# A change to a kernel

A Trainium2 kernel in raw Bass for eight cores. Each change is traced through the code before it is run; then its result is given, and at the end why.

## The inputs

From the reference program:

~~~python
D_MODEL = 1024
BATCH = 32
SEQ = 256
DEPTH = 4
DEC_BATCH = 2
DEC_SEQ = 2048
PAST_LEN = 256
GRID_W = 64
N_HEADS = 8
HEAD_DIM = 64
ATTN_WIDTH = N_HEADS * HEAD_DIM
CONV_WIDTH = D_MODEL // 2
CONV_K = 3
D_FF = 4 * D_MODEL
WIN_R = 8
WIN_C = 16
Q_BLOCK = 128
IN_COLS = 3 * ATTN_WIDTH + 3 * CONV_WIDTH + 2 * D_MODEL
SPLIT_POINTS = (ATTN_WIDTH, 2 * ATTN_WIDTH, 3 * ATTN_WIDTH,
                3 * ATTN_WIDTH + CONV_WIDTH, 3 * ATTN_WIDTH + 2 * CONV_WIDTH,
                3 * ATTN_WIDTH + 3 * CONV_WIDTH, 3 * ATTN_WIDTH + 3 * CONV_WIDTH + D_MODEL)
SCALE = HEAD_DIM ** -0.5
ALPHA = (2.0 * DEPTH) ** 0.25
BETA = (8.0 * DEPTH) ** -0.25
LN_EPS = 1e-5
def setup_inputs(seed: int = 0) -> dict:
    key = jax.random.key(seed)
    ks = jax.random.split(key, 32)
    n = jax.random.normal
    f32 = jnp.float32
    d = D_MODEL
    return {
        'x_prompt': n(ks[0], (BATCH, SEQ, d), f32),
        'x_sample': n(ks[1], (DEC_BATCH, DEC_SEQ, d), f32),
        'cache_k': n(ks[2], (DEC_BATCH, DEPTH, N_HEADS, PAST_LEN, HEAD_DIM), f32),
        'cache_v': n(ks[3], (DEC_BATCH, DEPTH, N_HEADS, PAST_LEN, HEAD_DIM), f32),
        'c': n(ks[4], (DEC_BATCH, d), f32),
        'c_ctx': n(ks[5], (d,), f32),
        'w_mod': n(ks[6], (DEPTH, d, 6 * d), f32) * (0.5 * d ** -0.5),
        'b_mod': n(ks[7], (DEPTH, 6 * d), f32) * 0.01,
        'w_in': n(ks[8], (DEPTH, d, IN_COLS), f32) * d ** -0.5,
        'rpb': n(ks[9], (DEPTH, N_HEADS, 2 * WIN_R - 1, 2 * WIN_C - 1), f32) * 0.5,
        'conv_w': n(ks[10], (DEPTH, CONV_K, CONV_WIDTH), f32) * CONV_K ** -0.5,
        'conv_b': n(ks[11], (DEPTH, CONV_WIDTH), f32) * 0.01,
        'w_attn_proj': n(ks[12], (DEPTH, ATTN_WIDTH, d), f32) * ATTN_WIDTH ** -0.5,
        'w_conv_proj': n(ks[13], (DEPTH, CONV_WIDTH, d), f32) * CONV_WIDTH ** -0.5,
        'w_o': n(ks[14], (DEPTH, d, d), f32) * (BETA * d ** -0.5),
        'ln1_g': 1.0 + 0.01 * n(ks[15], (DEPTH, d), f32),
        'ln1_b': 0.01 * n(ks[16], (DEPTH, d), f32),
        'w1': n(ks[17], (DEPTH, d, D_FF), f32) * d ** -0.5,
        'b1': 0.01 * n(ks[18], (DEPTH, D_FF), f32),
        'w2': n(ks[19], (DEPTH, D_FF, d), f32) * (BETA * D_FF ** -0.5),
        'b2': 0.01 * n(ks[20], (DEPTH, d), f32),
        'ln2_g': 1.0 + 0.01 * n(ks[21], (DEPTH, d), f32),
        'ln2_b': 0.01 * n(ks[22], (DEPTH, d), f32),
    }
~~~

## The kernel

This version passes the check below. Parts that the changes do not touch are left out, as marked.

~~~python
import numpy as np
from contextlib import ExitStack
import concourse.bass as bass
import concourse.mybir as mybir
from concourse.bass_utils import run_bass_kernel_spmd
F32 = mybir.dt.float32
BF16 = mybir.dt.bfloat16
AF = mybir.ActivationFunctionType
ALU = mybir.AluOpType
D = 1024
DEPTH = 4
H = 8
HD = 64
# ... lines 14 to 24 left out
TS = (256, 768, 1280, 0, 1792)
TN = (512, 512, 512, 256, 192)
# ... lines 27 to 34 left out
QBLK = 14
UNITS = ("A0", "A1", "A2", "A3", "A4", "A5", "U0", "U1", "U2", "U3", "G0", "G1", "G2", "G3", "G4", "G5", "G6", "B0", "B1", "M0", "M1", "M2")
UNITS_OF = {"k": ("A0", "A1"), "v": ("A4", "A2"), "q": ("A3", "A5"), "u": ("A0", "A1"), "cg": ("A4", "A2"),
            "ga0": ("A0", "A1"), "bg": ("A4", "A2"), "ap0": ("A3",), "ga1": ("B0", "B1"), "ap1": ("A5",),
            "gc0": ("A0", "A1"), "cp0": ("A3",), "gc1": ("A4", "A2"), "cp1": ("A5",), "wo": ("U0", "U1", "U2", "U3")}
W1_UNITS = (("A0", "A1", "A4", "A2"), ("U2", "U3", "G0", "G1"))
MOD_UNITS = ("G6", "M0", "M1", "M2")
# ... lines 42 to 47 stand in the diff
CO = {}
_at = 0
for _n, _w in (("bmod", 192), ("l1g", 32), ("l1b", 32), ("l2g", 32), ("l2b", 32), ("b1", 128), ("b2", 32), ("cw", 48),
               ("cb", 16), ("ctxb", 1), ("cond", 16), ("flag", 8)):
    CO[_n] = _at
    _at += _w
NCONST = _at
class Counts:
# ... lines 56 to 58 left out
    def sig(self, sem, *names, by=1):
        self.reached[sem] = self.reached.get(sem, 0) + by
        for n in names:
            self.events[n] = (sem, self.reached[sem])
        return self.sems[sem], by
    def at(self, *name):
        if self.table is None:
            return self.sems["pe_out"], 1
        sem, value = self.table[name]
        return self.sems[sem], value
class Ring:
# ... lines 70 to 76 left out
    def before(self, *name):
        k = self.place[name] - self.n
        return self.order[k] if k >= 0 else None
class Places:
    def __init__(self):
        self.last, self.had, self.where = {}, {}, {}
        self.turn = 0
    def take(self, places, *name):
        self.where[name] = tuple(places)
        self.had[name] = [self.last[p] for p in places if p in self.last]
        for p in places:
            self.last[p] = name
# ... lines 89 to 97 left out
def tile_steps(l, t):
    if t == 3:
        return [([("k", 0, 0, 256, 0), ("k", 1, 0, 256, 256)], [], 512)]
    n = TN[t]
    if t == 4:
        both = [([("x", 0, 0, n, 0), ("x", 1, 0, n, n)], [], 2 * n)]
        groups = ((0, 1, 2), (3, 4))
    else:
        both = [([("x", c, 0, n, 0)], [], n) for c in range(2)]
# ... lines 107 to 112 left out
    steps = []
    for g in groups:
# ... lines 115 to 129 left out
        steps.append((pieces, masks, off))
    return both + steps
def beats(l):
    steps = []
    for hp in range(4):
        for t in full_tiles(l):
            ts = tile_steps(l, t)
            for n, (pieces, masks, cols) in enumerate(ts):
                steps.append((hp, t, pieces, masks, cols, n == 0, n == len(ts) - 1))
    groups = [(kind, cc, t) for kind in ("u", "cg") for t, _ in z_tiles(l) for cc in range(4)]
    mods = list(range(4, 12)) if l == 0 else []
    units = []
    for n, w in enumerate(groups):
        if n < 4 * len(mods) and n % 4 == 3:
            units += [("mod", 0, mods[n // 4], 0), ("mod", 0, mods[n // 4], 1)]
        units += [w + (0,), w + (1,)]
    share = [3 if b >= 2 and steps[b - 2][5] else 1 for b in range(len(steps))]
    total, upto, between = sum(share), 0, []
    for b in range(len(steps)):
# ... lines 149 to 156 left out
def plan():
    bank, unit = Places(), Places()
    R = {"p": Ring(NPB), "pt": Ring(NPT), "sc": Ring(NSC)}
# ... lines 160 to 172 left out
    def kv(l, t, n, norm):
# ... lines 174 to 185 left out
    for l in range(DEPTH):
        tiles = full_tiles(l)
        last = tiles[-1]
        kvt = kv_tiles(l)
# ... lines 190 to 193 left out
        for n, (t, nk) in enumerate(kvt):
            kv(l, t, nk, full_tiles(l - 1)[-1] if n == 0 and l else None)
        for hp in range(4):
# ... lines 197 to 200 left out
        steps, between = beats(l)
# ... lines 202 to 225 left out
        for half in range(2):
# ... lines 227 to 236 left out
        for half in range(2):
# ... lines 238 to 283 left out
        if l + 1 == DEPTH:
            sums(l, 2, last)
            scratch(l, 2, last)
    return bank, unit, R
def emit(table):
    nc = bass.Bass("TRN2", target_bir_lowering=False)
    def din(name, shape, dt=F32):
        return nc.dram_tensor(name, list(shape), dt, kind="ExternalInput").ap()
    def dout(name, shape):
        return nc.dram_tensor(name, list(shape), F32, kind="ExternalOutput").ap()
    x_d = [din(f"x{t}", [128, 8 * TN[t]]) for t in range(5)]
# ... lines 295 to 306 left out
    y_o = [dout(f"y{t}", [128, 8 * TN[t]]) for t in range(4)]
    kT_o = dout("kT_out", [DEPTH, 512, NOUT])
    v_o = dout("v_out", [DEPTH, NOUT, 512])
    xs_d = [nc.dram_tensor(f"xs{t}", [128, 8 * TN[t]], F32).ap() for t in range(4)]
# ... lines 311 to 315 left out
    GK = sb("GK", [128, 14336], BF16)
# ... lines 317 to 331 left out
    XB = X[:, :].bitcast(BF16)
    SC = [SCR[:, 512 * i:512 * (i + 1)] for i in range(NSC)]
    MS = [X[:, 896 * i:896 * (i + 1)] for i in range(2)]
    EM = [XB[:, at_:at_ + 7168].rearrange("p (h f) -> p h f", h=2) for at_ in (3584, 24576)]
    V = XB[:, 10752:10752 + 13056].rearrange("p (c h f) -> p c h f", c=17, h=4)
    KT = GK[:, 0:8704].rearrange("p (h t) -> p h t", h=4)
# ... lines 338 to 352 left out
    sig, at = C.sig, C.at
    bank, unit, R = plan()
    def ps(*name):
        b = bank.where[name][0]
        return PS[b // 2][:, (b % 2) * 512:(b % 2) * 512 + 512]
# ... lines 358 to 361 left out
    pt = lambda *n: PT[R["pt"].slot(*n)]
    sc = lambda *n: SC[R["sc"].slot(*n)]
    xt = lambda t: X[:, XOFF[t]:XOFF[t] + 8 * TN[t]].rearrange("p (c n) -> p c n", c=8)
    cst = lambda n, i: CST[:, CO[n] + i:CO[n] + i + 1]
    cond = lambda t: 1 if t == 3 else 0
    der = lambda kind, t, c: DER[:, kind, cond(t), c:c + 1]
    tok = lambda t, n=None: slice(TS[t], TS[t] + (n or TN[t]))
    g1v = lambda t, c: GE[:, c, :] if t == 4 else GA[:, c, tok(t)]
    WIN_COLS = {"q": 0, "k": 512, "v": 1024, "u": 1536, "bg": 2048, "cg": 2560, "ga0": 3072, "ga1": 3584, "gc0": 4096, "gc1": 4608}
    def vslot(chunk):
        return (chunk - 2) % 17
# ... lines 373 to 375 left out
        if t == 3:
            return Z[:, cc, shift:shift + 256]
        b = 258 * (1 + 2 * t)
        return Z[:, cc, b:b + 516].rearrange("p (s w) -> p s w", w=258)[:, :, shift:shift + 256]
    def like_z(ap, t):
        return ap.rearrange("p (s w) -> p s w", w=256) if t < 3 else ap
    def tensor_program(e):
        def claim(*name):
            for freed in bank.had[name]:
                e.wait_ge(*at("psg_read", *freed))
        def group(name, n, halves, lhs, rhs, part=None, chunks=None):
            if not part:
                claim(*name)
            nk = 4 * len(halves)
            for kc in range(nk) if part is None else range(4 * part, 4 * part + 4):
                w = wunit(*halves[kc // 4])[:, kc % 4, :]
                if chunks:
                    e.wait_ge(*at(*chunks, kc))
                mm = e.matmul(ps(*name)[:, 0:n], lhsT=lhs(w, kc), rhs=rhs(w, kc), start=(kc == 0), stop=(kc == nk - 1))
            return mm
# ... lines 396 to 398 left out
        def mod_half_group(l, g, half):
            if half == 0:
                for kh in range(2):
                    e.wait_ge(*at("w", "mod", l, g, kh))
                claim("mod", l, g)
            for fl in (2 * half, 2 * half + 1):
                for kc in range(8):
                    mm = e.matmul(ps("mod", l, g)[:, 2 * fl:2 * fl + 2],
                                  lhsT=wunit("mod", l, g, kc // 4)[:, kc % 4, fl * 128:(fl + 1) * 128], rhs=SCB[:, kc, :],
                                  start=(kc == 0), stop=(kc == 7))
            if half:
                mm.then_inc(*sig("pe_out", ("w_read", "mod", l, g, 0), ("w_read", "mod", l, g, 1), ("psg", "mod", l, g)))
        def kv(l, t, n, last, norm):
# ... lines 412 to 417 left out
            for i in range(4):
                mm = group(("k", l, t, i), n, wk, lambda w, kc: w[:, i * 128:(i + 1) * 128], lambda w, kc: HM[:, kc, tok(t, n)],
                           chunks=("h", l, t) if t < 4 and i == 0 else None)
                mm.then_inc(*sig("pe_out", ("psg", "k", l, t, i), *([("w_read",) + w for w in wk] if last and i == 3 else [])))
# ... lines 422 to 425 left out
            for i in range(n // 128):
                mm = group(("v", l, t, i), 512, wv, lambda w, kc: HM[:, kc, TS[t] + i * 128:TS[t] + (i + 1) * 128], lambda w, kc: w)
                mm.then_inc(*sig("pe_out", ("psg", "v", l, t, i),
                                 *([("w_read",) + w for w in wv] if last and i == n // 128 - 1 else [])))
        def q_group(l, hp, t, last):
# ... lines 431 to 433 left out
            mm = group(("q", l, hp, t), TN[t], wq, lambda w, kc: w[:, hp * 128:(hp + 1) * 128], lambda w, kc: HM[:, kc, tok(t)])
            mm.then_inc(*sig("pe_out", ("psg", "q", l, hp, t), *([("w_read",) + w for w in wq] if last else [])))
        def z_group(kind, l, cc, t, n, half, first, last):
            wz = [(kind, l, 0), (kind, l, 1)]
            if first:
                loaded(*wz)
            mm = group((kind, l, cc, t), n, wz, lambda w, kc: w[:, cc * 128:(cc + 1) * 128], lambda w, kc: HM[:, kc, tok(t, n)],
                       half)
            if half:
                mm.then_inc(*sig("pe_out", ("psg", kind, l, cc, t), *([("w_read",) + w for w in wz] if last else [])))
        def attention(l):
            steps, between = beats(l)
            tiles = full_tiles(l)
# ... lines 447 to 460 stand in the diff
                    claim("s", l, b)
                    if first:
                        e.wait_ge(*at("q", l, hp, t))
                    pair = PS[b % 2]
                    for src, idx, q0, q1, off in pieces:
                        for h in range(2):
                            lo, hi = 64 * h, 64 * h + 64
                            if src == "k":
                                lhs = KT[lo:hi, hp, idx * 128:(idx + 1) * 128]
                            else:
                                lhs = KCX[lo:hi, hp, idx * 128:(idx + 1) * 128]
# ... lines 472 to 478 stand in the diff
                    prob = PB[R["p"].slot(l, b - 2)]
                    if first:
                        claim("acc", l, hp, t, 0)
                        claim("acc", l, hp, t, 1)
                    for n, (src, idx, q0, q1, off) in enumerate(pieces):
                        begin, end = first and n == 0, last and n == len(pieces) - 1
                        for part in range(2):
                            for h in range(2):
                                if part:
                                    lhs = ONES[:, 0:64]
                                elif src == "k":
                                    lhs = V[:, vslot(idx), hp, 128 * h:128 * h + 64]
                                else:
                                    lhs = VCX4[:, idx, hp, 128 * h:128 * h + 64]
                                mm = e.matmul(ps("acc", l, hp, t, part)[64 * h:64 * h + 64, q0:q1], lhsT=lhs,
                                              rhs=prob[:, h, off:off + q1 - q0], start=begin, stop=end)
                        if end:
# ... lines 496 to 503 stand in the diff
                for half in range(2):
                    wg = [(f"{gn}{half}", l, 0), (f"{gn}{half}", l, 1)]
                    wp = [(f"{pn}{half}", l, 0)]
                    wb = [("bg", l, 0), ("bg", l, 1)]
                    for t in tiles:
                        n = TN[t]
                        end = t == tiles[-1]
                        for ol in range(4):
                            oc = half * 4 + ol
                            if t == 0 and ol == 0:
                                loaded(*wg)
                            mm = group((gn, l, t, oc), n, wg, lambda w, kc: w[:, ol * 128:(ol + 1) * 128],
                                       lambda w, kc: HM[:, kc, tok(t)])
                            mm.then_inc(*sig("pe_out", ("psg", gn, l, t, oc),
                                             *([("w_read",) + w for w in wg] if end and ol == 3 else [])))
                            if rnd == 0 and half == 1:
                                if t == 0 and ol == 0:
                                    loaded(*wb)
                                mm = group(("bg", l, t, ol), n, wb, lambda w, kc: w[:, ol * 128:(ol + 1) * 128],
                                           lambda w, kc: HM[:, kc, tok(t)])
                                mm.then_inc(*sig("pe_out", ("psg", "bg", l, t, ol),
                                                 *([("w_read",) + w for w in wb] if end and ol == 3 else [])))
                            if t == 0 and ol == 0:
                                loaded(*wp)
                            if half == 0 and ol == 0:
                                e.wait_ge(*(at("attn", l, 3, t) if rnd == 0 else at("bgz", l, t, 3)))
                            mm = group((pn, l, t, oc), n, wp, lambda w, kc: w[:, ol * 128:(ol + 1) * 128],
                                       lambda w, kc: QA[:, kc, tok(t)] if rnd == 0 else zview(kc, t, 1))
                            mm.then_inc(*sig("pe_out", ("psg", pn, l, t, oc), *([("proj", l, rnd)] if end and oc == 7 else []),
                                             *([("w_read",) + w for w in wp] if end and ol == 3 else [])))
        def wo(l, t, last, norm):
# ... lines 535 to 538 left out
            for oc in range(8):
                if norm is not None and oc == 4:
                    ln_sums(l, 1, norm)
                mm = group(("wo", l, t, oc), TN[t], ww[oc // 4], lambda w, kc: w[:, (oc % 4) * 128:(oc % 4) * 128 + 128],
                           lambda w, kc: g1v(t, kc))
                mm.then_inc(*sig("pe_out", ("psg", "wo", l, t, oc), *([("wo", l, t)] if oc == 7 else []),
                                 *([("w_read",) + w for w in ww[0] + ww[1]] if last and oc == 7 else [])))
        def ln_sums(l, which, t):
            n = TN[t]
            claim("sum", l, which, t)
            claim("sq", l, which, t)
            for c in range(8):
                e.wait_ge(*at("ys", l, which, t, c))
                ys = YS2[:, c, 0:n] if which == 2 else g1v(t, c)
                e.matmul(ps("sum", l, which, t)[:, 0:n], lhsT=ONES[:, :], rhs=HM[:, c, tok(t)], start=(c == 0), stop=(c == 7))
                mm = e.matmul(ps("sq", l, which, t)[:, 0:n], lhsT=ONES[:, :], rhs=ys, start=(c == 0), stop=(c == 7))
            mm.then_inc(*sig("pe_out", ("psg", "sum", l, which, t), ("psg", "sq", l, which, t)))
        def w1(l, g, t, last, norm=None):
# ... lines 557 to 559 left out
            for fc in range(8):
                if norm is not None and fc == 4:
                    ln_sums(l, 1, norm)
                mm = group(("w1", l, g, t, fc), TN[t], ww[fc // 4], lambda w, kc: w[:, (fc % 4) * 128:(fc % 4) * 128 + 128],
                           lambda w, kc: HM[:, kc, tok(t)], chunks=("h2", l, t) if g == 0 and fc == 0 else None)
                mm.then_inc(*sig("pe_out", ("psg", "w1", l, g, t, fc),
                                 *([("w_read",) + w for w in ww[0] + ww[1]] if last and fc == 7 else [])))
        def w2(l, g, t, k, last, norm):
# ... lines 568 to 571 left out
            for oc in range(8):
                if norm is not None and oc == 4:
                    ln_sums(l, 2, norm)
                mm = group(("w2", l, g, t, oc), TN[t], ww[oc // 4], lambda w, kc: w[:, (oc % 4) * 128:(oc % 4) * 128 + 128],
                           lambda w, kc: HID[k % 2][:, kc, 0:TN[t]])
                mm.then_inc(*sig("pe_out", ("psg", "w2", l, g, t, oc), *([("ff_read", l, k)] if oc == 7 else []),
                                 *([("w_read",) + w for w in ww[0] + ww[1]] if last and oc == 7 else [])))
        def mod_half(l, k):
            m = mod_halves(l, k)
            if m:
                mod_half_group(l + 1, *m)
        e.wait_ge(*at("cond"))
        e.wait_ge(*at("ones"))
        for g in range(4):
            mod_half_group(0, g, 0)
            mod_half_group(0, g, 1)
        for l in range(DEPTH):
            tiles = full_tiles(l)
            kvt = kv_tiles(l)
            for n, (t, nk) in enumerate(kvt):
                kv(l, t, nk, n == len(kvt) - 1, full_tiles(l - 1)[-1] if n == 0 and l else None)
# ... lines 593 to 597 left out
            for n, t in enumerate(tiles):
# ... lines 599 to 601 left out
            for k, (g, t) in enumerate(items):
# ... lines 603 to 608 left out
    def scalar_program(e):
        def staged(name, n):
            freed = R["sc"].before(*name)
            if freed:
                if freed[0] in "kv":
                    e.wait_ge(*at("stg_out", *freed))
                else:
# ... lines 616 to 629 stand in the diff
                staged(name, 512)
            if (t, i) in ((0, 0), (1, 3)):
                x = 1 if t == 0 else 2
# ... lines 633 to 639 stand in the diff
            e.wait_ge(*at("ms", *k))
            if n == 0 and hp <= 1:
                for x in ((0, 1), (3,))[hp]:
                    e.wait_ge(*(at("spill", l - 1, x) if l else at("h", 0, x)))
                if hp == 1 and l <= 1:
                    e.wait_ge(*at("h", l, 4))
            if n == 0 and hp >= 2:
                e.wait_ge(*at("em_read", l, hp - 2))
            e.activation(out=EM[hp % 2][:, h, qt * QBLK * 64:(qt + 1) * QBLK * 64], in_=MS[n % 2], func=AF.Exp).then_inc(
                *sig("act_out", ("ms_read",) + k, ("em", l, hp)))
        def attention(l):
            steps, between = beats(l)
# ... lines 652 to 661 stand in the diff
                    hp, t = steps[b - 3][0], steps[b - 3][1]
                    n = TN[t]
                    freed = R["sc"].before("rden", l, hp, t)
                    if freed[0] in "kv":
                        e.wait_ge(*at("stg_out", *freed))
                    else:
                        e.wait_ge(*at("sc_read", *freed))
                    rd = sc("rden", l, hp, t)
                    e.wait_ge(*at("psg", "acc", l, hp, t))
                    e.activation(out=rd[:, 0:n], in_=ps("acc", l, hp, t, 1)[:, 0:n], func=AF.Ln).then_inc(
                        *sig("act_out", ("den_ln", l, hp, t), ("psg_read", "acc", l, hp, t, 1)))
                    e.wait_ge(*at("den_ln", l, hp, t))
                    e.activation(out=rd[:, 0:n], in_=rd[:, 0:n], func=AF.Exp, scale=-1.0).then_inc(
                        *sig("act_out", ("rden", l, hp, t)))
                if b < nb:
                    hp, t, pieces, masks, cols, first, last = steps[b]
                    freed = R["p"].before(l, b)
                    if freed:
                        e.wait_ge(*at("p_read", *freed))
                    e.wait_ge(*at("psg", "s", l, b))
                    pair = PS[b % 2][:, :].rearrange("p (e n) -> p e n", e=2)[:, :, 0:cols]
                    prob = PB[R["p"].slot(l, b)][:, :, 0:cols]
                    if pieces[0][0] == "x":
                        e.activation(out=prob, in_=pair, func=AF.Exp, bias=cst("ctxb", 0), scale=SCALE).then_inc(
                            *sig("act_out", ("e", l, b), ("p", l, b), ("psg_read", "s", l, b)))
                    elif not masks:
                        e.activation(out=prob, in_=pair, func=AF.Exp, scale=SCALE).then_inc(
                            *sig("act_out", ("e", l, b), ("p", l, b), ("psg_read", "s", l, b)))
# ... lines 690 to 696 stand in the diff
        def gates(l):
            tiles = full_tiles(l)
            for rnd, gn in enumerate(("ga", "gc")):
                for half in range(2):
                    for t in tiles:
                        for ol in range(4):
                            oc = half * 4 + ol
                            freed = R["pt"].before(gn, l, t, oc)
                            if freed:
                                e.wait_ge(*at("pt_read", *freed))
                            e.wait_ge(*at("psg", gn, l, t, oc))
                            e.activation(out=pt(gn, l, t, oc)[:, 0:TN[t]], in_=ps(gn, l, t, oc)[:, 0:TN[t]],
                                         func=AF.Sigmoid).then_inc(
                                *sig("act_out", (gn, l, t, oc), ("psg_read", gn, l, t, oc)))
        def ybys(l, which, t, c):
            n = TN[t]
# ... lines 713 to 715 left out
            if which == 2 and c == 0 and t != 0:
                ts = full_tiles(l)
                e.wait_ge(*at("psg", "sq", l, 2, ts[ts.index(t) - 1]))
            ys = YS2[:, c, 0:n] if which == 2 else g1v(t, c)
            e.activation(out=HM[:, c, tok(t)], in_=xt(t)[:, c, :], func=AF.Identity).then_inc(*sig("act_out"))
            e.activation(out=ys, in_=xt(t)[:, c, :], func=AF.Square).then_inc(*sig("act_out", ("ys", l, which, t, c)))
        def rstd(l, which, t):
            n = TN[t]
            buf = sc("rstd", l, which, t)
            e.wait_ge(*at("var", l, which, t))
            e.activation(out=buf[:, 0:n], in_=buf[:, 0:n], func=AF.Ln, bias=EPSC[:, 0:1], scale=1.0).then_inc(
                *sig("act_out", ("var_ln", l, which, t)))
            e.wait_ge(*at("var_ln", l, which, t))
            e.activation(out=buf[:, 0:n], in_=buf[:, 0:n], func=AF.Exp, scale=-0.5).then_inc(
                *sig("act_out", ("rstd", l, which, t)))
        def modulated(l, which, t, c):
# ... lines 732 to 735 left out
            e.activation(out=HM[:, c, tok(t)], in_=xt(t)[:, c, :], func=AF.Identity, bias=der(k + 1, t, c),
                         scale=der(k, t, c)).then_inc(*sig("act_out", names + (c,), names))
        def square(l, k, fc):
# ... lines 739 to 742 left out
            e.activation(out=HID[k % 2][:, fc, 0:TN[t]], in_=pt("w1", l, g, t, fc)[:, 0:TN[t]], func=AF.Square).then_inc(
                *sig("act_out", ("ff", l, g, t, fc), ("pt_read", "w1", l, g, t, fc)))
        def mlp(l):
            tiles = full_tiles(l)
            nt = len(tiles)
            for n, t in enumerate(tiles):
# ... lines 749 to 762 left out
            for k, (g, t) in enumerate(items):
                n = tiles.index(t)
                end = k + 1 == len(items)
                if not end and k >= 1:
# ... lines 767 to 770 left out
                if g == 3:
                    for c in range(8):
                        ybys(l, 2, t, c)
                        if n >= 2 and end:
# ... lines 775 to 777 left out
        def ln_tail(l):
            tiles = full_tiles(l)
            kvt = kv_tiles(l + 1) if l + 1 < DEPTH else ()
            for n in range(max(2, len(kvt))):
                if n == 1:
                    rstd(l, 2, tiles[-1])
                for c in range(10):
                    if c < 8 and n < len(kvt):
                        kv_evict(l + 1, n, c)
                    if c >= 2 and n < 2:
                        modulated(l, 2, tiles[len(tiles) - 2 + n], c - 2)
                if n < min(4, len(kvt)):
                    load_em(l + 1, 0, 2 * n)
                    load_em(l + 1, 0, 2 * n + 1)
# ... lines 792 to 802 stand in the diff
        for n in range(len(kv_tiles(0))):
            for c in range(8):
                kv_evict(0, n, c)
            if n < 4:
                load_em(0, 0, 2 * n)
                load_em(0, 0, 2 * n + 1)
        for l in range(DEPTH):
            attention(l)
# ... lines 811 to 813 left out
    def vector_program(e):
        def mod_in(l, g):
            e.wait_ge(*at("psg", "mod", l, g))
            b0 = CO["bmod"] + l * 48 + g * 4
            e.tensor_tensor(out=MODV[:, l % 2, g * 4:g * 4 + 4, :], in0=ps("mod", l, g)[:, 0:8].rearrange("p (f k) -> p f k", k=2),
                            in1=CST[:, b0:b0 + 4].unsqueeze(2).to_broadcast([128, 4, 2]), op=ALU.add).then_inc(
                *sig("dve_out", ("modv", l, g), ("psg_read", "mod", l, g)))
# ... lines 821 to 826 left out
            e.tensor_scalar_mul(out=DER[:, 2, :, :], in0=modv(l, 2), scalar1=1.0 / ALPHA).then_inc(*sig("dve_out", ("g_mix", l)))
            e.tensor_scalar_mul(out=DER[:, 5, :, :], in0=modv(l, 5), scalar1=1.0 / ALPHA).then_inc(*sig("dve_out", ("g_ff", l)))
# ... lines 829 to 833 left out
            e.tensor_scalar_add(out=DER[:, 3, :, :], in0=modv(l, 4), scalar1=1.0).then_inc(*sig("dve_out", ("sc2", l)))
# ... lines 835 to 844 left out
            e.tensor_scalar_add(out=DER[:, 0, :, :], in0=modv(l, 1), scalar1=1.0).then_inc(*sig("dve_out", ("sc1", l)))
            e.wait_ge(*at("sc1", l))
            if l == 0:
                e.tensor_scalar_add(out=DER[:, 1, :, :], in0=modv(l, 0), scalar1=0.0).then_inc(*sig("dve_out", ("der_h", l)))
# ... lines 849 to 857 left out
        def attention(l):
            steps, between = beats(l)
            tiles = full_tiles(l)
            zt = z_tiles(l)
            nb = len(steps)
            def evict_between(units):
                for kind, cc, zt_, half in units:
                    if kind == "mod":
                        if half:
                            mod_in(0, zt_)
                    elif half:
                        n = dict(zt)[zt_]
                        src = like_z(ps(kind, l, cc, zt_)[:, 0:n], zt_)
                        dst = zview(cc, zt_, 1, n)
                        e.wait_ge(*at("psg", kind, l, cc, zt_))
                        if kind == "u":
                            e.tensor_copy(out=dst, in_=src).then_inc(
                                *sig("dve_out", ("u", l, cc, zt_), ("psg_read", kind, l, cc, zt_)))
                        else:
                            e.wait_ge(*at("u", l, cc, zt_))
                            e.tensor_tensor(out=dst, in0=src, in1=dst, op=ALU.mult).then_inc(
                                *sig("dve_out", ("z", l), ("psg_read", kind, l, cc, zt_)))
            for hp in range(1, 4, 2):
                for t in tiles:
                    e.wait_ge(*at("psg", "q", l, hp, t))
                    e.tensor_copy(out=QA[:, hp, tok(t)], in_=ps("q", l, hp, t)[:, 0:TN[t]]).then_inc(
                        *sig("dve_out", ("q", l, hp, t), ("psg_read", "q", l, hp, t)))
            for b in range(nb + 3):
                if b < nb:
                    evict_between(between[b])
                if b >= 3 and steps[b - 3][6]:
                    hp, t = steps[b - 3][0], steps[b - 3][1]
                    n = TN[t]
                    e.wait_ge(*at("rden", l, hp, t))
                    e.tensor_tensor(out=QA[:, hp, tok(t)], in0=ps("acc", l, hp, t, 0)[:, 0:n],
                                    in1=sc("rden", l, hp, t)[:, 0:n], op=ALU.mult).then_inc(
                        *sig("dve_out", ("attn", l, hp, t), ("psg_read", "acc", l, hp, t, 0), ("sc_read", "rden", l, hp, t)))
                if b >= nb:
                    continue
                hp, t, pieces, masks, cols, first, last = steps[b]
                if masks:
                    e.wait_ge(*at("em", l, hp))
                    e.wait_ge(*at("e", l, b))
                    prob = PB[R["p"].slot(l, b)]
# ... lines 902 to 906 left out
        def halo(l):
# ... lines 908 to 911 left out
            e.tensor_tensor(out=zb[:, :, 1:7, 0], in0=zb[:, :, 0:6, 256], in1=fl(0, 6), op=ALU.mult).then_inc(*sig("dve_out"))
            if l <= 1:
                e.tensor_tensor(out=Z[:, :, EZ], in0=zb[:, :, 6, 256], in1=CST[:, CO["flag"] + 6:CO["flag"] + 7].to_broadcast([128, 4]),
                                op=ALU.mult).then_inc(*sig("dve_out"))
                e.tensor_tensor(out=zb[:, :, 6, 257], in0=Z[:, :, EZ + 1], in1=CST[:, CO["flag"] + 6:CO["flag"] + 7].to_broadcast([128, 4]),
                                op=ALU.mult).then_inc(*sig("dve_out"))
            else:
                e.memset(Z[:, :, EZ - 1:EZ], 0.0).then_inc(*sig("dve_out"))
# ... lines 920 to 925 stand in the diff
            freed = R["sc"].before("conv", l, t, cc)
            if freed[0] in "kv":
                e.wait_ge(*at("stg_out", *freed))
            s = like_z(sc("conv", l, t, cc)[:, 0:n], t)
            e.tensor_scalar(out=s, in0=zview(cc, t, 1), scalar1=CST[:, wb + 1:wb + 2], scalar2=cst("cb", l * 4 + cc),
                            op0=ALU.mult, op1=ALU.add).then_inc(*sig("dve_out", ("conv_mid", l, t, cc)))
            e.wait_ge(*at("conv_mid", l, t, cc))
# ... lines 933 to 937 left out
        def gates(l):
            tiles = full_tiles(l)
            for half in range(2):
                for t in tiles:
                    n = TN[t]
                    for ol in range(4):
                        oc = half * 4 + ol
                        if half == 1:
                            conv(l, t, ol)
                            e.wait_ge(*at("conv", l, t, ol))
                            e.wait_ge(*at("psg", "bg", l, t, ol))
                            e.tensor_tensor(out=zview(ol, t, 1), in0=like_z(ps("bg", l, t, ol)[:, 0:n], t),
                                            in1=like_z(sc("conv", l, t, ol)[:, 0:n], t), op=ALU.mult).then_inc(
                                *sig("dve_out", ("bgz", l, t, ol), ("psg_read", "bg", l, t, ol), ("sc_read", "conv", l, t, ol)))
                        e.wait_ge(*at("ga", l, t, oc))
                        e.wait_ge(*at("psg", "ap", l, t, oc))
                        e.tensor_tensor(out=g1v(t, oc), in0=ps("ap", l, t, oc)[:, 0:n], in1=pt("ga", l, t, oc)[:, 0:n],
                                        op=ALU.mult).then_inc(
                            *sig("dve_out", ("g_attn", l, t, oc), ("psg_read", "ap", l, t, oc), ("pt_read", "ga", l, t, oc)))
            for half in range(2):
                for t in tiles:
                    n = TN[t]
                    for ol in range(4):
                        oc = half * 4 + ol
                        freed = R["pt"].before("gconv", l, t, oc)
                        if freed:
                            e.wait_ge(*at("pt_read", *freed))
                        tmp = pt("gconv", l, t, oc)
                        e.wait_ge(*at("gc", l, t, oc))
                        e.wait_ge(*at("psg", "cp", l, t, oc))
                        e.tensor_tensor(out=tmp[:, 0:n], in0=ps("cp", l, t, oc)[:, 0:n], in1=pt("gc", l, t, oc)[:, 0:n],
                                        op=ALU.mult).then_inc(
                            *sig("dve_out", ("gconv", l, t, oc), ("psg_read", "cp", l, t, oc), ("pt_read", "gc", l, t, oc)))
# ... lines 971 to 973 left out
        def residual(l, which, name, t, oc, kind, after=None):
            if after:
                e.wait_ge(*at(*after))
            e.wait_ge(*at("psg", *name))
            e.scalar_tensor_tensor(out=xt(t)[:, oc, :], in0=ps(*name)[:, 0:TN[t]], scalar=der(kind, t, oc), in1=xt(t)[:, oc, :],
                                   op0=ALU.mult, op1=ALU.add).then_inc(
                *sig("dve_out", ("x_sum", l, which, t, oc), ("psg_read",) + name, ("x_acc",) + name))
        def ln_chain(l, which, t):
            n = TN[t]
            mean, var, sq = (sc(x, l, which, t)[:, 0:n] for x in ("mean", "rstd", "nmr"))
            for x in ("mean", "rstd", "nmr"):
                freed = R["sc"].before(x, l, which, t)
                if freed and freed[0] in "kv":
                    e.wait_ge(*at("stg_out", *freed))
            e.wait_ge(*at("psg", "sum", l, which, t))
            e.tensor_scalar_mul(out=mean, in0=ps("sum", l, which, t)[:, 0:n], scalar1=1.0 / D).then_inc(
                *sig("dve_out", ("mean", l, which, t), ("psg_read", "sum", l, which, t)))
            e.wait_ge(*at("mean", l, which, t))
            e.tensor_tensor(out=sq, in0=mean, in1=mean, op=ALU.mult).then_inc(*sig("dve_out", ("mean_sq", l, which, t)))
            e.wait_ge(*at("mean_sq", l, which, t))
            e.scalar_tensor_tensor(out=var, in0=ps("sq", l, which, t)[:, 0:n], scalar=1.0 / D, in1=sq, op0=ALU.mult,
                                   op1=ALU.subtract).then_inc(
                *sig("dve_out", ("var", l, which, t), ("psg_read", "sq", l, which, t)))
        def ln_shift(l, which, t):
            n = TN[t]
            mean, rs, nmr = (sc(x, l, which, t)[:, 0:n] for x in ("mean", "rstd", "nmr"))
            e.wait_ge(*at("rstd", l, which, t))
            e.scalar_tensor_tensor(out=nmr, in0=mean, scalar=-1.0, in1=rs, op0=ALU.mult, op1=ALU.mult).then_inc(
                *sig("dve_out", ("nmr", l, which, t), ("sc_read", "mean", l, which, t)))
        def ln_apply(l, which, t, c):
            n = TN[t]
# ... lines 1005 to 1007 left out
            e.tensor_tensor(out=x, in0=x, in1=sc("rstd", l, which, t)[:, 0:n], op=ALU.mult).then_inc(
                *sig("dve_out", ("x_rstd", l, which, t, c), ("sc_read", "rstd", l, which, t)))
            e.wait_ge(*at("x_rstd", l, which, t, c))
            e.tensor_tensor(out=x, in0=x, in1=sc("nmr", l, which, t)[:, 0:n], op=ALU.add).then_inc(
                *sig("dve_out", ("x_norm", l, which, t, c), ("sc_read", "nmr", l, which, t)))
        def relu(l, g, t, fc):
            freed = R["pt"].before("w1", l, g, t, fc)
            if freed:
                e.wait_ge(*at("pt_read", *freed))
            e.wait_ge(*at("psg", "w1", l, g, t, fc))
            e.tensor_scalar(out=pt("w1", l, g, t, fc)[:, 0:TN[t]], in0=ps("w1", l, g, t, fc)[:, 0:TN[t]],
                            scalar1=cst("b1", l * 32 + g * 8 + fc), scalar2=0.0, op0=ALU.add, op1=ALU.max).then_inc(
                *sig("dve_out", ("relu", l, g, t, fc), ("psg_read", "w1", l, g, t, fc)))
# ... lines 1021 to 1024 left out
        def mlp(l):
# ... lines 1026 to 1028 left out
            for n, t in enumerate(tiles):
# ... lines 1030 to 1044 left out
            for k, (g, t) in enumerate(items):
# ... lines 1046 to 1073 left out
        for t in range(5):
            e.wait_ge(*at("x", t))
            for c in range(8):
                e.tensor_scalar(out=HM[:, c, tok(t)], in0=xt(t)[:, c, :], scalar1=der(0, t, c), scalar2=der(1, t, c),
                                op0=ALU.mult, op1=ALU.add).then_inc(*sig("dve_out", ("h", 0, t, c), ("h", 0, t)))
            if t == 4:
                e.wait_ge(*at("xk"))
                for c in range(8):
# ... lines 1082 to 1087 stand in the diff
            mlp(l)
    def gpsimd_program(e):
        def load(wd, l, r0, c0, *name):
            for freed in unit.had[name]:
                e.wait_ge(*at("w_read", *freed))
            e.dma_start(out=wunit(*name), in_=wd[l, r0:r0 + 512, c0:c0 + 512].rearrange("(k p) n -> p k n", p=128)).then_inc(
                *sig(wsem(*name), ("w",) + name, by=16))
# ... lines 1095 to 1097 left out
        def load_ctx(l):
            e.dma_start(out=KCX[:, :, :], in_=kctx_d[l]).then_inc(*sig("kctx_in", ("kctx", l), by=16))
            e.dma_start(out=VCX[:, :].rearrange("p (c n) -> p c n", c=2), in_=vctx_d[l]).then_inc(
                *sig("vctx_in", ("vctx", l), by=16))
# ... lines 1102 to 1113 left out
        def load_mod(l, g, kh):
            load(wmod_d, l, kh * 512, g * 512, "mod", l, g, kh)
# ... lines 1116 to 1128 left out
        for l in range(DEPTH):
# ... lines 1130 to 1165 left out
            e.wait_ge(*at("psg", "sq", l, 1, tiles[-1]))
# ... lines 1167 to 1186 left out
    def sync_program(e):
        def kv_out(l, t):
            for w in "kv":
                for i in range(4 if w == "k" else TN[t] // 128):
                    k = R["sc"].slot(w, l, t, i)
                    e.wait_ge(*at("stg", w, l, t, i))
                    if w == "k":
                        e.dma_start(out=kT_o[l, i * 128:(i + 1) * 128, tok(t)], in_=SC[k][:, 0:TN[t]]).then_inc(
                            *sig(f"stage{k}", ("stg_out", w, l, t, i), by=16))
                    else:
                        e.dma_start(out=v_o[l, TS[t] + i * 128:TS[t] + (i + 1) * 128, :], in_=SC[k][:, :]).then_inc(
                            *sig(f"stage{k}", ("stg_out", w, l, t, i), by=16))
        def spill(l, t):
            e.wait_ge(*at("x_next", l, 2, t, 7))
            e.dma_start(out=xs_d[t][:, :], in_=X[:, XOFF[t]:XOFF[t] + 8 * TN[t]]).then_inc(
                *sig(f"spill{t}", ("spill", l, t), by=16))
        def tables(l, hp, first, count):
            for n in range(first, first + count):
                k = (l, hp * 2 + n // 4, n % 4)
                if hp == 0 and n == 0:
                    e.wait_ge(*(at("spill", l - 1, 0) if l else at("h", 0, 0)))
# ... lines 1208 to 1212 left out
        def back(l, t):
            src = x_d[t] if l == 0 or t == 4 else xs_d[t]
            if l:
                e.wait_ge(*at("spill", l - 1, t))
            e.dma_start(out=X[:, XOFF[t]:XOFF[t] + 8 * TN[t]], in_=src[:, :]).then_inc(
                *sig(f"x_in{t}", ("x_back", l, t), by=16))
        e.dma_start(out=CST[:, :], in_=const_d[:, :]).then_inc(*sig("const_in", ("const",), by=16))
        for t in range(5):
# ... lines 1221 to 1223 left out
            e.dma_start(out=X[:, XOFF[t]:XOFF[t] + 8 * TN[t]], in_=x_d[t][:, :]).then_inc(*sig(f"x_in{t}", ("x", t), by=16))
        e.dma_start(out=XK, in_=xk_d[:, :].rearrange("p (c n) -> p c n", c=8)).then_inc(*sig("kv_x_in", ("xk",), by=16))
# ... lines 1226 to 1246 left out
        for t in range(4):
            e.wait_ge(*at("x_next", DEPTH - 1, 2, t, 7))
            e.dma_start(out=y_o[t][:, :], in_=X[:, XOFF[t]:XOFF[t] + 8 * TN[t]]).then_inc(*sig("y_out", ("y",), by=16))
        e.wait_ge(*at("y"))
        for k in range(NSC):
            last = [n for n in R["sc"].order if R["sc"].slot(*n) == k and n[0] in "kv"][-1]
            e.wait_ge(*at("stg_out", *last))
# ... lines 1254 to 1290 left out
    for c, (j0, j1), at, base in places:
# ... lines 1292 to 1312 left out
def kernel(x_prompt, x_sample, cache_k, cache_v, c, c_ctx, w_mod, b_mod, w_in, rpb, conv_w, conv_b,
# ... lines 1314 to 1321 left out
    for core in range(NCORES):
# ... lines 1323 to 1365 left out
    R = res.results
# ... lines 1367 to 1373 left out
    nk = np.empty((32, DEPTH, H, 256, HD), np.float32)
    nv = np.empty((32, DEPTH, H, 256, HD), np.float32)
    cut = TOP_ROWS * 64
    for core in range(NCORES):
# ... lines 1378 to 1389 left out
~~~

## The check

Each version is built for the chip and then run in the instruction-level simulator with its race detector on. The run must end, and the outputs must be finite and agree with the reference within bounds. A version can fail by a data race, a semaphore race, a deadlock, NaN or inf, wrong values, a read of memory that it has not written, or a refusal by the build. The simulator fills memory that was never written with NaN and refuses most reads of bytes that still belong to an earlier tile.

## Change 1, to the kernel above

~~~diff
--- before.py
+++ after.py
@@ -42,6 +42,7 @@
 MOD_AT = 3
 W2_UNITS = (("A3", "A5", "U0", "U1"), ("G2", "G3", "G4", "G5"))
 NPB, NPT, NSC = 5, 6, 6
+DVE_TILES = (2, 3)
 SEMS = (("pe_out", "act_out", "dve_out", "pool_out", "const_in", "kv_x_in", "kctx_in", "vctx_in", "mask0", "mask1", "y_out")
         + tuple(f"x_in{t}" for t in range(5)) + tuple(f"spill{t}" for t in range(4))
         + tuple(f"stage{k}" for k in range(NSC)) + tuple("w_" + u for u in UNITS))
@@ -447,14 +448,9 @@
             zt = z_tiles(l)
             e.wait_ge(*at("kctx", l))
             e.wait_ge(*at("vctx", l))
-            e.wait_ge(*at("k_in", l))
-            e.wait_ge(*at("v_in", l))
-            def dense(units):
-                for kind, i, j, half in units:
-                    if kind == "mod":
-                        mod_half_group(0, j, half)
-                    else:
-                        z_group(kind, l, i, j, dict(zt)[j], half, i == 0 and j == 0 and half == 0, i == 3 and j == zt[-1][0])
+            for by in ("act", "dve"):
+                e.wait_ge(*at("k_in", l, by))
+                e.wait_ge(*at("v_in", l, by))
             for b in range(len(steps) + 2):
                 if b < len(steps):
                     hp, t, pieces, masks, cols, first, last = steps[b]
@@ -472,7 +468,11 @@
                             mm = e.matmul(pair[:, 512 * h + off:512 * h + off + q1 - q0], lhsT=lhs,
                                           rhs=QA[lo:hi, hp, TS[t] + q0:TS[t] + q1], start=True, stop=True)
                     mm.then_inc(*sig("pe_out", ("psg", "s", l, b)))
-                    dense(between[b][:1])
+                    for kind, i, j, half in between[b]:
+                        if kind == "mod":
+                            mod_half_group(0, j, half)
+                        else:
+                            z_group(kind, l, i, j, dict(zt)[j], half, i == 0 and j == 0 and half == 0, i == 3 and j == zt[-1][0])
                 if b >= 2:
                     hp, t, pieces, masks, cols, first, last = steps[b - 2]
                     e.wait_ge(*at("p", l, b - 2))
@@ -496,8 +496,6 @@
                             mm.then_inc(*sig("pe_out", ("psg", "acc", l, hp, t), ("p_read", l, b - 2), ("pv", l)))
                     if not last:
                         mm.then_inc(*sig("pe_out", ("p_read", l, b - 2)))
-                if b < len(steps):
-                    dense(between[b][1:])
         def gates(l):
             tiles = full_tiles(l)
             for rnd, (gn, pn) in enumerate((("ga", "ap"), ("gc", "cp"))):
@@ -616,14 +614,14 @@
                     e.wait_ge(*at("sc_read", *freed))
             e.activation(out=sc(*name)[:, 0:n], in_=ps(*name)[:, 0:n], func=AF.Identity).then_inc(
                 *sig("act_out", ("stg",) + name))
-        def k_evict(l, t, i, n, last):
+        def k_evict(l, t, i, n):
             name = ("k", l, t, i)
             e.wait_ge(*at("psg", *name))
             if t < 4:
                 staged(name, n)
             e.activation(out=KT[:, i, tok(t, n)], in_=ps(*name)[:, 0:n], func=AF.Identity).then_inc(
-                *sig("act_out", ("psg_read",) + name, *([("k_in", l)] if last else [])))
-        def v_evict(l, t, i, last):
+                *sig("act_out", ("psg_read",) + name, ("k_in", l, "act")))
+        def v_evict(l, t, i):
             name = ("v", l, t, i)
             e.wait_ge(*at("psg", *name))
             if t < 4:
@@ -633,7 +631,7 @@
                 e.wait_ge(*(at("spill", l - 1, x) if l else at("h", 0, x)))
             e.activation(out=V[:, vslot(TS[t] // 128 + i), :, :].rearrange("p h (s f) -> p h s f", s=3)[:, :, 0:3:2, :],
                          in_=ps(*name).rearrange("p (h s f) -> p h s f", h=4, s=2), func=AF.Identity).then_inc(
-                *sig("act_out", ("psg_read",) + name, *([("v_in", l)] if last else [])))
+                *sig("act_out", ("psg_read",) + name, ("v_in", l, "act")))
         def load_em(l, hp, n):
             h, qt = n // 4, n % 4
             k = (l, hp * 2 + h, qt)
@@ -652,10 +650,12 @@
             tiles = full_tiles(l)
             nb = len(steps)
             for hp in range(0, 4, 2):
-                for t in tiles:
+                for n, t in enumerate(tiles):
                     e.wait_ge(*at("psg", "q", l, hp, t))
                     e.activation(out=QA[:, hp, tok(t)], in_=ps("q", l, hp, t)[:, 0:TN[t]], func=AF.Identity).then_inc(
                         *sig("act_out", ("q", l, hp, t), ("psg_read", "q", l, hp, t)))
+                    if n < 4:
+                        load_em(l, 1, 2 * hp + n)
             starts = [b for b in range(nb) if steps[b][5] and steps[b][1] == 0] + [nb]
             for b in range(nb + 3):
                 if b >= 3 and steps[b - 3][6]:
@@ -690,7 +690,7 @@
                     else:
                         e.activation(out=prob, in_=pair, func=AF.Exp, scale=SCALE).then_inc(
                             *sig("act_out", ("e", l, b), ("psg_read", "s", l, b)))
-                    if hp < 3:
+                    if 1 <= hp < 3:
                         at_b = b - starts[hp]
                         if at_b % 2 == 0 and at_b < 16:
                             load_em(l, hp + 1, at_b // 2)
@@ -792,11 +792,12 @@
         def kv_evict(l, n, c):
             kvt = kv_tiles(l)
             t, nk = kvt[n]
-            end = n == len(kvt) - 1
+            if t in DVE_TILES:
+                return
             if c < 4:
-                k_evict(l, t, c, nk, end and c == 3)
+                k_evict(l, t, c, nk)
             elif c - 4 < nk // 128:
-                v_evict(l, t, c - 4, end and c - 4 == nk // 128 - 1)
+                v_evict(l, t, c - 4)
         e.wait_ge(*at("const"))
         e.activation(out=SCB[:, :, :], in_=CST[:, CO["cond"]:CO["cond"] + 16].rearrange("p (k n) -> p k n", k=8),
                      func=AF.Silu).then_inc(*sig("act_out", ("cond",)))
@@ -920,6 +921,26 @@
             e.tensor_tensor(out=zb[:, :, 0:6, 257], in0=zb[:, :, 1:7, 1], in1=fl(0, 6), op=ALU.mult).then_inc(
                 *sig("dve_out", ("halo", l)))
             e.wait_ge(*at("halo", l))
+        def kv_evict(l):
+            for t in DVE_TILES:
+                n = TN[t]
+                if l and t == 2:
+                    e.wait_ge(*at("spill", l - 1, t))
+                for w, i in [("k", i) for i in range(4)] + [("v", i) for i in range(n // 128)]:
+                    name = (w, l, t, i)
+                    cols = n if w == "k" else 512
+                    freed = R["sc"].before(*name)
+                    if freed:
+                        e.wait_ge(*at(*(("stg_out",) if freed[0] in "kv" else ("sc_read",)), *freed))
+                    e.wait_ge(*at("psg", *name))
+                    e.tensor_copy(out=sc(*name)[:, 0:cols], in_=ps(*name)[:, 0:cols]).then_inc(*sig("dve_out", ("stg",) + name))
+                    if w == "k":
+                        e.tensor_copy(out=KT[:, i, tok(t)], in_=ps(*name)[:, 0:n]).then_inc(
+                            *sig("dve_out", ("psg_read",) + name, ("k_in", l, "dve")))
+                    else:
+                        e.tensor_copy(out=V[:, vslot(TS[t] // 128 + i), :, :].rearrange("p h (s f) -> p h s f", s=3)[:, :, 0:3:2, :],
+                                      in_=ps(*name).rearrange("p (h s f) -> p h s f", h=4, s=2)).then_inc(
+                            *sig("dve_out", ("psg_read",) + name, ("v_in", l, "dve")))
         def conv(l, t, cc):
             n = TN[t]
             wb = CO["cw"] + (l * 4 + cc) * 3
@@ -1082,6 +1103,7 @@
                     e.tensor_scalar(out=HM[:, c, NFULL:NKV], in0=XK[:, c, :], scalar1=der(0, t, c), scalar2=der(1, t, c),
                                     op0=ALU.mult, op1=ALU.add).then_inc(*sig("dve_out", ("h", 0, t)))
         for l in range(DEPTH):
+            kv_evict(l)
             attention(l)
             derive(l)
             gates(l)
~~~

### Trace

1. Hunks in order.
 - `DVE_TILES = (2, 3)` is added; the rings stay 5, 6 and 6.
 - PE `attention`: four waits (`k_in`, `v_in`, each by `act` and `dve`), and all of `between[b]` is issued before PV(b-2) instead of one unit before it and the rest after.
 - ACT `k_evict`/`v_evict`: lose `last`; every eviction signs `("k_in", l, "act")` or `("v_in", l, "act")`.
 - ACT `attention`: `load_em(l, 1, ...)` moves into the q eviction loop; the beat loop loads only for `1 <= hp < 3`.
 - ACT `kv_evict` returns for tiles 2 and 3.
 - DVE gains `kv_evict(l)` before `attention(l)`: SC slots, KT, V, PSUM banks, `dve_out`.

2. Event names. `sig` overwrites `events[n]`, so `k_in, l, act` ends at the last ACT eviction and the `dve` one at tile 3, i = 3 (v: i = 1). PE waits for both kinds. ACT still evicts tiles 0 and 1, so its names exist. The printed code has no other use of the old two-part names; whether an omitted line has one cannot be read.

3. Legality of the new DVE instructions. `tensor_copy` from PSUM to SBUF has one PSUM input, fp32 to fp32 for SC and fp32 to bf16 for KT and V. The V output is `p h s f`, three free dims, matching `in_`. Tile 2 gives 4 + 4 groups, tile 3 gives 4 + 2. `sc(*name)[:, 0:cols]` is at most 512 wide. None has two SBUF inputs, so the hang rule does not apply.

4. V overwrites X: is the spill ordered? V starts at fp32 column 5376, 384 per slot. Tile 2: chunks 10 to 13, slots 8 to 11, columns 8448 to 9984. Tile 3: chunks 0 and 1, slots 15 and 16, columns 11136 to 11904. The old waits ((0,0) on x = 1, (1,3) on x = 2) match a layout with X tile 2 at 8192 to 12288; `XOFF` itself is not printed. The new code has `if l and t == 2: e.wait_ge(*at("spill", l - 1, t))`, before both tiles.

5. What of the readers of X tile 2 that produce `h`? At l = 0 DVE reads them itself; for l > 0 `modulated` on ACT does. DVE's V write waits for `psg v`, and PE reached that only after `chunks=("h", l, t)` waited on all eight chunks of tile 2 in the first k group. Both cases are ordered through PE.

6. KT overlays GK. Could a weight there still be read by w2 of layer l-1? PE issues `kv(l)` after that w2, and matmuls complete in program order by the Trainium skill's TensorE page, so `psg k` implies those reads ended. KT columns of tiles 2 and 3 (1280 to 1792, 0 to 256) are disjoint from ACT's.

7. SC ring, six slots. With tiles in order 0, 1, 2, 3, k0 of tile 2 succeeds k2 of tile 1: the wait is `stg_out`, posted by sync. Tile 2's v2 succeeds its own k0, which sync stores after `stg`. DVE waits in ring order and sync stores in that order, so no cycle forms. Later users (`rden`, `conv`, `mean`) wait for `stg_out`, whose DMA followed the DVE write.

8. PSUM. Each k or v group has a bank; `psg_read` rides on the second DVE copy, and VectorE's queue is strict FIFO, so PE's next `claim` cannot pass the staging copy. ACT evicts other groups' banks, so no two engines meet on one.

9. Does DVE's place in program order lock with ACT? At l > 0 DVE first finishes mlp(l-1), including the last tile's norm. That needs `rstd` at n = 1 of `ln_tail`, after ACT evicted tile 0; PE computed the sums within `kv` n = 0. ACT at n = 2 has nothing to evict and takes its mask loads. Even if sync puts those tables behind `kv_out(l, 2)`, DVE is free to supply the stages. PE's tile 4 waits for banks that DVE frees. If `kv_tiles` put 3 before 2, DVE's order would jam; its body is omitted, though `h` is built 0 to 4 and the V waits assume ascending tiles.

10. Moved `load_em(l, 1, ...)`. hp = 0 gives n = 0..3, hp = 2 gives 4..7: all eight once, in the table order, MS parity intact. At least four tiles exist since `y_o` has four. At n = 0 it waits for `spill l-1, 3`, and for `h, l, 4` at l <= 1; both come from work already issued. EM[1] is fp32 columns 12288 to 15872, apart from V. Formerly its first table was needed at beat 0, right after these q evictions; printed `tables` does not show a dependency on the q work, though its interior and the sync order are omitted.

11. Remaining loads: hp 2 begins at `starts[1]` and hp 3 at `starts[2]`, with `em_read(l, hp - 2)` kept. DVE waits for `em, l, hp` before masking.

12. The moved dense units: can PE stall in beat b before PV(b-2)? A unit may need the bank of an earlier unit, which DVE evicts by beat b. To reach beat b, DVE needs `e(b-1)` and the accumulator of step b-4, whose PV ran in PE beat b-2. Neither needs PV(b-2). `evict_between(between[b])` waits for those units, now all issued earlier.

13. Is the bank plan, left unchanged, at odds with that order? Its attention part is omitted. If a unit shared a bank with the accumulator claimed in that same beat and was planned after it, its `claim` would now wait on a read of an accumulator whose PV comes later in PE's order; likely no unit does. Then units and that accumulator use different banks and their order commutes. The weights of `z_group` are awaited by `loaded` as before.

14. P ring of five: ACT at b needs `p_read(b-5)`, issued by PE in beat b-3. The move delays PV within a beat only.

15. Weighing: no printed line opens a fault. The riskiest access is DVE writing V over X tile 2, closed by `e.wait_ge(*at("spill", l - 1, t))` and the `psg v` chain. The remaining doubt is a hang through the omitted tile, sync or bank order. The forecast is a pass.

Verdict before the run: it passes the check (chance of passing: 80 in 100).

### Result

The version passed the check.

## Why change 1 passed

A near version failed with a data race:

~~~text
PsumBankConflict: PSUM bank conflict (core 0): DVE READ(PS3) and the earlier Activation READ(PS3) both use PSUM bank 6, partitions 0-31, and nothing orders them: the earlier instruction is Activation instruction #38 and engine DVE is only synchronized with Activation instructions through #24.
Prior Instruction I-26165 : ACT Activation out=[dt.bfloat16@GK_set+1280:[[14336, 128], [1, 512]]] in=[dt.float32@PS3_set:[[1024, 128], [1, 512]], 0, 1, 0] func=ActivationFunctionType.Identity  update:S[s_act_out]++1
Current Instruction I-31757 : DVE TensorCopy out=[dt.float32@SCR_set+2048:[[3072, 128], [1, 512]]] in=[dt.float32@PS3_set:[[1024, 128], [1, 512]]]  update:S[s_dve_out]++1
~~~

From that version to this one (the hunks that bear on the fault; 4 others are left out):

~~~diff
--- before.py
+++ after.py
@@ -385,6 +385,4 @@
             for freed in bank.had[name]:
                 e.wait_ge(*at("psg_read", *freed))
-                if freed[0] in ("k", "v") and freed[2] in STAGED_BY_DVE:
-                    e.wait_ge(*at("stg", *freed))
         def group(name, n, halves, lhs, rhs, part=None, chunks=None):
             if not part:
@@ -616,15 +615,15 @@
             e.activation(out=sc(*name)[:, 0:n], in_=ps(*name)[:, 0:n], func=AF.Identity).then_inc(
                 *sig("act_out", ("stg",) + name))
-        def k_evict(l, t, i, n, last):
+        def k_evict(l, t, i, n):
             name = ("k", l, t, i)
             e.wait_ge(*at("psg", *name))
-            if t < 2:
+            if t < 4:
                 staged(name, n)
             e.activation(out=KT[:, i, tok(t, n)], in_=ps(*name)[:, 0:n], func=AF.Identity).then_inc(
-                *sig("act_out", ("psg_read",) + name, *([("k_in", l)] if last else [])))
-        def v_evict(l, t, i, last):
+                *sig("act_out", ("psg_read",) + name, ("k_in", l, "act")))
+        def v_evict(l, t, i):
             name = ("v", l, t, i)
             e.wait_ge(*at("psg", *name))
-            if t < 2:
+            if t < 4:
                 staged(name, 512)
             if (t, i) in ((0, 0), (1, 3)):
@@ -794,9 +793,10 @@
             kvt = kv_tiles(l)
             t, nk = kvt[n]
-            end = n == len(kvt) - 1
+            if t in DVE_TILES:
+                return
             if c < 4:
-                k_evict(l, t, c, nk, end and c == 3)
+                k_evict(l, t, c, nk)
             elif c - 4 < nk // 128:
-                v_evict(l, t, c - 4, end and c - 4 == nk // 128 - 1)
+                v_evict(l, t, c - 4)
         e.wait_ge(*at("const"))
         e.activation(out=SCB[:, :, :], in_=CST[:, CO["cond"]:CO["cond"] + 16].rearrange("p (k n) -> p k n", k=8),
@@ -922,12 +922,24 @@
                 *sig("dve_out", ("halo", l)))
             e.wait_ge(*at("halo", l))
-        def kv_staged(l):
-            for t in STAGED_BY_DVE:
-                for name, n in [(("k", l, t, i), TN[t]) for i in range(4)] + [(("v", l, t, i), 512) for i in range(TN[t] // 128)]:
+        def kv_evict(l):
+            for t in DVE_TILES:
+                n = TN[t]
+                if l and t == 2:
+                    e.wait_ge(*at("spill", l - 1, t))
+                for w, i in [("k", i) for i in range(4)] + [("v", i) for i in range(n // 128)]:
+                    name = (w, l, t, i)
+                    cols = n if w == "k" else 512
                     freed = R["sc"].before(*name)
                     if freed:
                         e.wait_ge(*at(*(("stg_out",) if freed[0] in "kv" else ("sc_read",)), *freed))
                     e.wait_ge(*at("psg", *name))
-                    e.tensor_copy(out=sc(*name)[:, 0:n], in_=ps(*name)[:, 0:n]).then_inc(*sig("dve_out", ("stg",) + name))
+                    e.tensor_copy(out=sc(*name)[:, 0:cols], in_=ps(*name)[:, 0:cols]).then_inc(*sig("dve_out", ("stg",) + name))
+                    if w == "k":
+                        e.tensor_copy(out=KT[:, i, tok(t)], in_=ps(*name)[:, 0:n]).then_inc(
+                            *sig("dve_out", ("psg_read",) + name, ("k_in", l, "dve")))
+                    else:
+                        e.tensor_copy(out=V[:, vslot(TS[t] // 128 + i), :, :].rearrange("p h (s f) -> p h s f", s=3)[:, :, 0:3:2, :],
+                                      in_=ps(*name).rearrange("p (h s f) -> p h s f", h=4, s=2)).then_inc(
+                            *sig("dve_out", ("psg_read",) + name, ("v_in", l, "dve")))
         def conv(l, t, cc):
             n = TN[t]
~~~

The place most likely to break was the PSUM bank of a k or v group of tiles 0 to 3, which is read twice: once for staging, once for `KT` or `V`.

The near version split those reads. `kv_staged` copied the bank to `SC` on DVE, while ACT's `k_evict` copied it to `KT`. For the bank, both waited only for `at("psg", *name)`; DVE's other wait, for its `SC` slot, reached back only to ACT's staging of k2 of tile 1. The message's pair fits one group, k of layer 0, tile 2, i = 0. `GK_set+1280` is `KT[:, 0, 1280:1792]`. `SCR_set+2048` is slot 4, and that group is entry 16 of the six-slot ring: 16 mod 6 = 4. The near version's extra `at("stg", *freed)` wait in `claim` held only PE, so neither reader waited for the other.

Here `if t in DVE_TILES: return` takes ACT out of tiles 2 and 3, and `kv_evict` issues both `tensor_copy` reads on DVE. `psg_read` rides on the second copy and VectorE is strict FIFO, so the one wait in `claim` covers both reads. The original kernel had both reads on ACT.

The deciding rule comes from the message and the Trainium skill's PSUM page: two engines on one bank and quadrant must be ordered, two reads included. For l > 0, DVE's V writes over X are held by `at("spill", l - 1, t)`; at l = 0 DVE itself read that part of X earlier, to build `h`, and its V writes are ordered behind that read through PE, by the wait on `psg v`.

The trace in hindsight. The forecast was right. Step 8 decided it: `psg_read` rides on DVE's second copy, and ACT evicts only other groups' banks.

The numbers recount: ring entry 16 follows entry 10, k2 of tile 1; V columns 8448 to 9984 and 11136 to 11904; `em_read` and `p_read` distances as stated.

Steps 4 (`XOFF`), 6 (where the weight units lie), 7 and 10 (sync order), 9 (`kv_tiles` order) and 13 (bank plan) rested partly on left-out lines. The pass settles the hang doubts of steps 9, 10, 12 and 13 for the simulator; the chip was not run.

To carry over. When part of a PSUM eviction moves to another engine, check every remaining reader of that bank: two reads on different engines need an order between them, and a wait placed only before the next matmul does not give it.
